# A change to a kernel

A Trainium2 kernel in raw Bass. Each change is traced through the code before it is run; then its result is given, and at the end why.

## The inputs

From the reference program:

~~~python
D_MODEL = 1024
BATCH = 1
SEQ = 512
DEPTH = 1
HG_WIDTH = D_MODEL // 2
HG_HEAD_DIM = 128
HG_HEADS = HG_WIDTH // HG_HEAD_DIM
ML_WIDTH = D_MODEL - HG_WIDTH
ML_V_DIM = 128
ML_HEADS = ML_WIDTH // ML_V_DIM
ML_QK_DIM = ML_V_DIM // 2
D_MIX = HG_WIDTH + ML_WIDTH
CONV_WIDTH = 4
D_FF = 2816
CHUNK = 64
EPS = 1e-6
SPLIT_SIZES = (HG_WIDTH, HG_WIDTH, HG_WIDTH, HG_WIDTH,
               ML_HEADS * ML_QK_DIM, ML_HEADS * ML_QK_DIM,
               ML_WIDTH, ML_WIDTH,
               ML_HEADS, ML_HEADS)
D_IN = 4 * HG_WIDTH + 2 * ML_HEADS * ML_QK_DIM + 2 * ML_WIDTH + 2 * ML_HEADS
PLE_DIM = 256
FFN_RES_WEIGHT = 0.5
NORM_EPS = 1e-6
Q_BLOCK = 128
MLA_HEADS = 8
MLA_NOPE = 64
MLA_ROPE = 32
MLA_QK = MLA_NOPE + MLA_ROPE
MLA_V = 64
Q_LORA = 384
KV_LORA = 256
ROPE_BASE = 10000.0
SB_HEADS = 8
SB_HEAD_DIM = 64
SB_WIDTH = SB_HEADS * SB_HEAD_DIM
MLA_WIDTH = MLA_HEADS * MLA_V
COL_CQ = Q_LORA
COL_CKV = KV_LORA
COL_KROPE = MLA_ROPE
COL_SB = 3 * SB_WIDTH
def setup_inputs(seed=0):
    out = dict(first_inputs(seed))
    for name, value in second_inputs(seed + 1).items():
        if name != "x":
            out[name + "_2"] = value
    return out
def setup_inputs(seed=0):
    import zlib
    import numpy as np
    out = dict(_drawn_inputs(seed))
    spreads = {}
    factors = {'conv_b': 4.801,
     'ffn1_norm_2': 8.0,
     'mix_norm_2': 8.0,
     'q_latent_norm_2': 8.0,
     'kv_latent_norm_2': 8.0,
     'q_head_norm_2': 8.0,
     'k_head_norm_2': 8.0,
     'ffn2_norm_2': 23.198,
     'ple_norm_2': 64.0,
     'p_2': 2.772,
     'w_ple_gate_2': 4.148,
     'w_ple_proj_2': 2.77}
    for name, (base, spread) in spreads.items():
        noise = np.random.default_rng([zlib.crc32(name.encode()), seed]).standard_normal(out[name].shape)
        drawn = base * np.exp(spread * noise) if base else spread * noise
        out[name] = __import__('jax').numpy.asarray(drawn.astype(out[name].dtype))
    for name, factor in factors.items():
        out[name] = (out[name] * factor).astype(out[name].dtype)
    return out
~~~

## The kernel

This version passes the check below. Parts that the changes do not touch are left out, as marked.

~~~python
import numpy as np
import concourse.bass as bass
from concourse import mybir
from concourse.alu_op_type import AluOpType as ALU
F32 = mybir.dt.float32
F32R = mybir.dt.float32r
I32 = mybir.dt.int32
U32 = mybir.dt.uint32
BF16 = mybir.dt.bfloat16
ACT = mybir.ActivationFunctionType
AX = mybir.AxisListType
P = 128
T = 512
# ... lines 14 to 21 left out
CH = 64
NC = T // CH
ML_QK = 64
CONV = 4
AH = 8
NOPE, ROPE, QK, HV = 64, 32, 96, 64
KCQ, KCKV = 3, 2
HALF = KF // 2
SLOT = 1152
RAW, PAIR = 3, 3
NEVER = -1e30
C_ID, C_ONE, C_LE, C_LT, C_NSUF, C_NONE, C_NGT, C_NGE, C_LEVEL = (i * P for i in range(9))
LEVELS = (1, 2, 4, 8, 16, 32)
C_RESET = C_LEVEL + (len(LEVELS) + 1) * CH
C_SEL = C_RESET + T
C_FREQ = C_SEL + HEADS * P
N_CONST = C_FREQ + ROPE // 2
PARAMS = {}
_n = 0
for _name, _w in (("norm_pre", 3 * KD), ("conv_w", CONV * HEADS), ("conv_b", HEADS),
                  ("lb", 2 * HEADS), ("hgrn_norm", HEADS), ("mlstm_norm", HEADS), ("ffn1_norm", KD),
                  ("mix_norm", KD), ("q_latent", KCQ), ("kv_latent", KCKV), ("ffn2_norm", KD), ("ple_norm", KD)):
    PARAMS[_name] = _n
    _n += _w
# ... lines 46 to 51 stand in the diff
    return next(c + j * P - t0 for (n, t0, w, c) in CAUSAL[NT:] if n == i)
SUMMED = [(T, P, 0, 1), (T + P, 2 * T, P, 2), (T + P, 2 * P, T + P, 2), (T + 2 * P, 3 * P, 0, 2),
          (2 * T, 2 * P, T + P, 2), (2 * T + P, 3 * P, 0, 1)]
ROWS = [(3, 0), (2, T), (0, T + 3 * P), (1, 2 * T)]
GATE_AT = 18
LATENT_AT = KF - 2 * (KCQ + KCKV)
LO_AT = 12
FIRST = [4, 5, 6, 7, 0, 1, 2, 3]
FILL = [8, 9, 10, 11, 16, 17, 18, 19, 28, 20, 21, 22, 23, 12, 13, 14, 15, 24, 25, 26, 27]
MIX_ORDER = FIRST + FILL
CHUNKS = ([("ffn1_in", i) for i in range(2 * KF)] + [("ffn1_out", i) for i in range(KF)]
          + [("mix_in", i) for i in MIX_ORDER] + [("mix_out", i) for i in range(KD)]
          + [("ffn2_in", i) for i in range(2 * KF)] + [("ffn2_out", i) for i in range(KF)]
          + [("ffn3_in", i) for i in range(2 * KF)] + [("ffn3_out", i) for i in range(KF)]
          + [("proj_in", i) for i in range(34)] + [(name, i) for i in range(2) for name in ("q_up", "kv_up")]
          + [("branch", i) for i in range(KD)] + [("proj_out", i) for i in range(KD)]
          + [("ffn4_in", i) for i in range(2 * KF)] + [("ffn4_out", i) for i in range(KF)]
          + [("embed", i) for i in range(10)])
NUMBER = {c: n for n, c in enumerate(CHUNKS)}
NORM = {name: n + 1 for n, name in enumerate(("hg", "ml", "ql", "kl"))}
FFN_IN = ("ffn1_in", "ffn2_in", "ffn3_in", "ffn4_in")
FFN_OUT = ("ffn1_out", "ffn2_out", "ffn3_out", "ffn4_out")
CHUNK_BANK = (4, 5, 6, 7)
# ... lines 75 to 84 left out
class Box:
    def __init__(self, nc, a, out):
        self.nc, self.a, self.out = nc, a, out
        at = (nc.sbuf_base + 63) // 64 * 64
        def place(name, cols, dt, offset):
            return nc.alloc_sbuf_tensor_at(name, [P, cols], dt, offset=offset)
        self.const = place("const", N_CONST, F32, at); at += N_CONST * 4 + (-N_CONST * 4) % 64
# ... lines 92 to 95 left out
        for s in range(RAW):
# ... lines 97 to 117 left out
        self.psum = nc.alloc_psum_tensor("psum", [P, 8 * T], F32)
        self.ps = [self.psum[:, b * T:(b + 1) * T] for b in range(8)]
        self.y_ss, self.y_r, self.x_ss, self.x_r = (self.misc[:, NT * n:NT * (n + 1)] for n in range(4))
        self.half = self.misc[:, 16:16 + NT]
        self.eps = self.misc[:, 252:253], self.misc[:, 253:254]
        sem = nc.alloc_semaphore
        self.ident_loaded, self.param_loaded, self.consts_loaded = sem("ident_loaded"), sem("param_loaded"), sem("consts_loaded")
        self.x_loaded = [sem(f"x{t}_loaded") for t in range(NT)]
        self.bias_loaded, self.positions_loaded = sem("bias_loaded"), sem("positions_loaded")
        self.gains_loaded, self.p_loaded, self.stored = sem("gains_loaded"), sem("p_loaded"), sem("stored")
        self.w_landed = [sem(f"w_landed{s}") for s in range(RAW)]
# ... lines 129 to 138 left out
        self.proj_scaled = sem("proj_scaled")
        self.pair_hi, self.pair_lo, self.last_lo = sem("pair_hi"), sem("pair_lo"), sem("last_lo")
        self.qf_taken, self.filled, self.gates_done = sem("qf_taken"), sem("filled"), sem("gates_done")
        self.lb_step, self.lb_exp, self.k_done, self.logf_done = sem("lb_step"), sem("lb_exp"), sem("k_done"), sem("logf_done")
        self.s_zero, self.g_done, self.ends_done = sem("s_zero"), sem("g_done"), sem("ends_done")
        self.expo_in, self.expo, self.level_mul = sem("expo_in"), sem("expo"), sem("level_mul")
        self.scored, self.kept = sem("scored"), sem("kept")
        self.turned, self.turned_copied = sem("turned"), sem("turned_copied")
        self.kv_done, self.state_done = sem("kv_done"), sem("state_done")
        self.hd_out, self.hd_copied, self.hd_sq, self.hd_summed = sem("hd_out"), sem("hd_copied"), sem("hd_sq"), sem("hd_summed")
        self.hd_scaled, self.hd_turned = sem("hd_scaled"), sem("hd_turned")
        self.hd_gated = sem("hd_gated")
        self.conv_step, self.conv_silu = sem("conv_step"), sem("conv_silu")
        self.seq_dve, self.seq_act, self.rows_turned, self.cols_done = sem("seq_dve"), sem("seq_act"), sem("rows_turned"), sem("cols_done")
        self.m_spread, self.decayed = sem("m_spread"), sem("decayed")
        self.qk_product, self.weighed, self.masked = sem("qk_product"), sem("weighed"), sem("masked")
        self.den_step = sem("den_step")
        self.rope_step, self.rope_tables = sem("rope_step"), sem("rope_tables")
        self.lat_sq, self.lat_summed, self.lat_scaled = sem("lat_sq"), sem("lat_summed"), sem("lat_scaled")
        self.lat_hi, self.lat_lo, self.gate_sig = sem("lat_hi"), sem("lat_lo"), sem("gate_sig")
        self.rope_gains_loaded, self.rope_ready = sem("rope_gains_loaded"), sem("rope_ready")
        self.kr_turned, self.kr_step = sem("kr_turned"), sem("kr_step")
        self.up_done, self.head_sq, self.head_summed = sem("up_done"), sem("head_sq"), sem("head_summed")
        self.head_root, self.head_inv, self.head_normed = sem("head_root"), sem("head_inv"), sem("head_normed")
# ... lines 163 to 168 stand in the diff
        self.logits_done, self.row_max, self.neg_max = sem("logits_done"), sem("row_max"), sem("neg_max")
        self.probs_done, self.rs_inv, self.divided = sem("probs_done"), sem("rs_inv"), sem("divided")
        self.p_turned, self.p_copied, self.o_values, self.o_out = sem("p_turned"), sem("p_copied"), sem("o_values"), sem("o_out")
        self.merge_dve, self.merge_hi, self.merge_lo = sem("merge_dve"), sem("merge_hi"), sem("merge_lo")
        self.p_hi, self.p_lo = sem("p_hi"), sem("p_lo")
        self.e_gate, self.e_proj = sem("e_gate"), sem("e_proj")
        self.e_sig, self.e_mul, self.x_final = sem("e_sig"), sem("e_mul"), sem("x_final")
    def cst(self, c, n=P, rows=slice(0, P)):
        return self.const[rows, c:c + n]
    def par(self, name, i, rows=slice(0, P)):
        c = PARAMS[name] + i
        return self.param[rows, c:c + 1]
    def B(self, n):
        return self.big[:, n * 4 * T:(n + 1) * 4 * T]
    def pair(self, name, i):
        n = NUMBER[name, i]
        return n, self.hi[n % PAIR], self.lo[n % PAIR]
def tile(t, i):
    return t[:, i * T:(i + 1) * T]
PRE_GAIN = (("norm_pre", 0), ("norm_pre", KD), ("norm_pre", 2 * KD), ("ffn1_norm", 0), ("mix_norm", 0), ("ffn2_norm", 0), ("ple_norm", 0))
def pre_gain(k, s, t):
    name, first = PRE_GAIN[s]
    return k.par(name, first + t)
# ... lines 192 to 194 left out
    return k.misc[:, 194 + s % 2 * NT:194 + (s % 2 + 1) * NT]
def wait_factors(k, eng, s):
    eng.wait_ge(k.factor_inv, LATE.index(s) + 1)
def wait_stream(k, eng, s, i):
    if s:
        eng.wait_ge(k.x_updated, NT * (s - 1) + i + 1)
    else:
        eng.wait_ge(k.x_loaded[i], 16)
def out_tile(k, i):
    return k.psum[:, OUT_BANK[i] * T:(OUT_BANK[i] + 2) * T]
def wait_out(k, eng, st, i):
    if i < NT - 1:
        eng.wait_ge(k.y_ready, 3 * st + i + 1)
    else:
        eng.wait_ge(k.w_used, NUMBER[LAST_OUT[st]] + 1)
def wait_out_taken(k, eng, st, i):
    eng.wait_ge(k.x_updated, NT * st + i + 1)
def turned_pair(k, p, t):
    return k.psum[:, TURN_BANK[p] * T + 2 * t * P:TURN_BANK[p] * T + 2 * (t + 1) * P]
def pair_of(u, t, p):
    return u[:, t * T + 2 * p * P:t * T + 2 * (p + 1) * P]
def fill_bank(tile_number):
# ... lines 217 to 226 stand in the diff
            sp.wait_ge(k.w_split, 2 * (n - RAW + 1))
        sp.dma_start(k.raw[n % RAW][:, 0:src.shape[-1]], src).then_inc(k.w_landed[n % RAW], 16)
    for n in range(2 * NT):
        h, i = n // NT, n % NT
        c = i * D + h * T
        sp.wait_ge(k.x_final, n + 1)
        sp.dma_start(k.out[:, c:c + T], k.x[:, c:c + T]).then_inc(k.stored, 16)
    sp.wait_ge(k.stored, 16 * 2 * NT)
def pool_split(k, n):
    pool = k.nc.gpsimd
    name, i = CHUNKS[n]
    cols = k.a[name][i].shape[-1]
    raw, hi, lo = k.raw[n % RAW][:, 0:cols], k.hi[n % PAIR][:, 0:cols], k.lo[n % PAIR][:, 0:cols]
    pool.wait_ge(k.w_landed[n % RAW], 16 * (n // RAW + 1))
    if n >= PAIR:
        pool.wait_ge(k.w_used, n - PAIR + 1)
    pool.tensor_scalar(hi, raw, 1.0, 1.0, ALU.mult, ALU.mult).then_inc(k.w_split, 1)
    pool.wait_ge(k.w_split, 2 * n + 1)
    pool.tensor_tensor(lo, raw, hi.bitcast(F32), ALU.subtract).then_inc(k.w_split, 1)
def pool_attend(k):
    pool, H = k.nc.gpsimd, Heads(k)
    def pairs(h):
# ... lines 249 to 251 left out
    for h in range(AH):
        if h < AH - 1:
# ... lines 254 to 259 left out
def gpsimd_program(k):
    pool = k.nc.gpsimd
    spare = NUMBER["branch", 0] + 1
    for n in range(len(CHUNKS)):
        if n == spare:
            pool_attend(k)
            pool.wait_ge(k.soft_summed, AH)
# ... lines 267 to 283 left out
        pe.wait_ge(k.u_lo, 2 * KD * s + 3 + i % 2)
    for place, t in enumerate(FEATURES):
        pe.wait_ge(k.u_lo, 2 * KD * s + KD * p + place + 1)
        m = mm3(pe, k.ps[bank][:, 2 * p * P:2 * (p + 1) * P], hi, lo, slice(t * P, (t + 1) * P),
                pair_of(k.uhi, t, p), pair_of(k.ulo, t, p), place == 0, place == KD - 1)
    if p:
        m.then_inc(k.w_used, 1)
def pe_turn_tile(k, s, i):
    pe = k.nc.tensor
    if s in LATE:
        wait_stream(k, pe, s, i)
    else:
        pe.wait_ge(k.x_diag, i + 1)
    if s and i in (0, 2):
        wait_out_taken(k, pe, s - 1, i + 1)
    for t in range(KD):
        c = TURN_BANK[i // 2] * T + (2 * t + i % 2) * P
        x = x_tile(k, i)[:, t * P:(t + 1) * P]
        if s in LATE:
            m = pe.transpose(k.psum[:, c:c + P], x, k.cst(C_ID))
        else:
            m = pe.matmul(k.psum[:, c:c + P], x, k.diag[:, i * P:(i + 1) * P], start=True, stop=True)
    m.then_inc(k.x_turned, 1)
def pe_enter(k, s, name, c0=0, c1=1):
    pe_turn_tile(k, s, 0)
    pe_turn_tile(k, s, 1)
    pe_turn_tile(k, s, 2)
    if s == 0:
        pe_dense_half(k, s, name, c0, CHUNK_BANK[0], 0)
    pe_turn_tile(k, s, 3)
    if s:
        pe_dense_half(k, s, name, c0, CHUNK_BANK[0], 0)
    pe_dense_half(k, s, name, c1, CHUNK_BANK[1], 0)
    pe_dense_half(k, s, name, c0, CHUNK_BANK[0], 1)
    pe_dense_half(k, s, name, c1, CHUNK_BANK[1], 1)
    if s in LATE:
        pe_spread_factors(k, s)
def pe_spread_factors(k, s):
    pe = k.nc.tensor
    wait_factors(k, pe, s)
    for i in range(NT):
        m = pe.transpose(k.ps[0][:, i * P:(i + 1) * P], factors(k, s)[:, i:i + 1].broadcast_to([P, P]), k.cst(C_ID))
    m.then_inc(k.factor_spread, 1)
def pe_out_tile(k, i, kk, hi, lo, xhi, xlo, h, last):
    pe = k.nc.tensor
    bank, tokens, cols = k.ps[OUT_BANK[i] + h], slice(i * P, (i + 1) * P), slice(h * T, (h + 1) * T)
    pe.matmul(bank, xhi(kk)[:, tokens], hi[:, cols], start=kk == 0, stop=False)
    pe.matmul(bank, xhi(kk)[:, tokens], lo[:, cols], start=False, stop=False)
    return pe.matmul(bank, xlo(kk)[:, tokens], hi[:, cols], start=False, stop=last)
def pe_out(k, st, name, count, xhi, xlo, ready, free, order):
    pe = k.nc.tensor
    for kk in range(count - TAIL):
        n, hi, lo = k.pair(name, kk)
        pe.wait_ge(k.w_split, 2 * n + 2)
        ready(kk)
# ... lines 339 to 376 left out
def pe_turn(k, src, dst_bank, n):
    pe = k.nc.tensor
    for q in range(n):
        m = pe.transpose(k.psum[:, dst_bank * T + q * P:dst_bank * T + (q + 1) * P], src[:, q * P:(q + 1) * P], k.cst(C_ID))
    m.then_inc(k.turned, 1)
def pe_causal_values(pe, out, v, w):
    blocks = sorted(CAUSAL, key=lambda x: (x[0], x[1]))
    for n, (i, t0, width, c) in enumerate(blocks):
        m = pe.matmul(out[:, t0:t0 + width], v(i), w[:, c:c + width], start=n == 0, stop=n == len(blocks) - 1, skip_group_check=True)
    return m
def state(k, c, h):
    at = 8 * T + (c - 1) * HEADS * P if c <= 4 else 24 * T + (c - 5) * HEADS * P
    return k.big[:, at + h * P:at + (h + 1) * P]
class Gated:
    def __init__(self, k):
# ... lines 392 to 395 left out
        self.S = k.scf[:, T:3 * T]
        self.level = lambda n: k.psum[:, n % 2 * 2 * T:(n % 2 + 1) * 2 * T]
# ... lines 398 to 413 left out
def pe_gated_mixer(k):
    pe, g = k.nc.tensor, Gated(k)
    pe.wait_ge(k.consts_loaded, 16)
# ... lines 417 to 421 left out
    def fill(i):
        idx = FILL.index(i)
        if idx < 2:
            pe.wait_ge(k.qf_taken, 5 + idx)
        else:
            wait_filled(k, pe, FILL[idx - 2])
        pe_dense(k, "mix_in", i, fill_bank(i))
# ... lines 429 to 447 left out
    def kv(*chunks):
# ... lines 449 to 452 left out
        for h in range(HEADS):
            for c in chunks:
                rows = slice(c % 2 * CH, (c % 2 + 1) * CH)
                t = slice((h * NT + c // 2) * P, (h * NT + c // 2 + 1) * P)
                m = pe.matmul(k.ps[6 + c % 2][:, h * P:(h + 1) * P], g.kt[rows, t], g.v[rows, t], start=True, stop=True)
                if h == HEADS - 1:
                    m.then_inc(k.kv_done, 1)
    def hgrn_out(h):
# ... lines 461 to 463 left out
        elif h == 0:
# ... lines 465 to 468 left out
        for c in range(NC):
            half, s = slice(c % 2 * CH, (c % 2 + 1) * CH), h * NT + c // 2
            pe.matmul(k.ps[b][half, c // 2 * P:(c // 2 + 1) * P], g.S[half, s * CH:(s + 1) * CH], g.v[half, s * P:(s + 1) * P],
                      start=c < 2, stop=True, skip_group_check=True)
        for c in range(1, NC):
            half = slice(c % 2 * CH, (c % 2 + 1) * CH)
            m = pe.matmul(k.ps[b][half, c // 2 * P:(c // 2 + 1) * P], qe[:, h * T + c * CH:h * T + (c + 1) * CH],
                          state(k, c, h), start=False, stop=True, skip_group_check=True)
        m.then_inc(k.hd_out, 1)
    def logits(h):
        rows = slice((h % 2) * ML_QK, (h % 2 + 1) * ML_QK)
        qh, kh = tile(g.mqk, h // 2)[rows, :], tile(g.mqk, 2 + h // 2)[rows, :]
# ... lines 481 to 487 left out
        pe.matmul(k.ps[3], k.const[0:HEADS, C_SEL + h * P:C_SEL + (h + 1) * P], g.M, start=True, stop=True).then_inc(k.m_spread, 1)
        for (i, t0, n, c) in ML_CAUSAL:
            m = pe.matmul(k.psum[:, c:c + n], kh[:, i * P:(i + 1) * P], qh[:, t0:t0 + n], start=True, stop=True)
        m.then_inc(k.qk_product, 1)
    def values(h):
        E = g.E[h % 2]
        pe.wait_ge(k.masked, h + 1)
        if h:
            pe.wait_ge(k.hd_copied, HEADS + h)
        else:
            pe.wait_ge(k.cols_done, 1)
        for j in range(NT):
            to = out_at(j)
            for i in range(j + 1):
                c = ML_BASE[i] + (j - i) * P
                m = pe.matmul(k.psum[:, to:to + P + 1], E[:, c:c + P], g.mv1(h * NT + i), start=i == 0, stop=i == j)
        m.then_inc(k.hd_out, 1)
    def rows():
        pe.wait_ge(k.seq_act, 4)
        pe.wait_ge(k.hd_copied, 3)
        for n, row in ((0, g.w), (1, g.z)):
            for i in range(NT):
                c = (n * NT + i) * HEADS
                m = pe.transpose(k.ps[6][:, c:c + HEADS], row[:, i * P:(i + 1) * P], k.const[0:HEADS, C_ID:C_ID + HEADS])
        m.then_inc(k.rows_turned, 1)
    def turn_outputs(first, o):
        for h in range(HEADS):
            pe.wait_ge(k.hd_scaled, first + h + 1)
            for i in range(NT):
# ... lines 517 to 524 stand in the diff
    fill(10)
    level(2)
    fill(11)
    level(3)
    fill(16)
    wait_filled(k, pe, 11)
    turn_heads(g.v_in, HEADS)
    level(4)
    kv(0, 1)
    fill(17)
    level(5)
    kv(2, 3)
    fill(18)
    level(6)
    kv(4, 5)
    fill(19)
    kv(6)
    fill(28)
    hgrn_out(0)
    hgrn_out(1)
    fill(20)
    hgrn_out(2)
    hgrn_out(3)
    fill(21)
    fill(22)
    rows()
    fill(23)
# ... lines 552 to 554 left out
    fill(12)
    logits(0)
    fill(13)
    values(0)
    logits(1)
    fill(14)
    values(1)
    logits(2)
    fill(15)
    values(2)
    logits(3)
    fill(24)
# ... lines 567 to 569 left out
    fill(25)
    fill(26)
    fill(27)
# ... lines 573 to 575 left out
    def free(i):
        if i == 0:
            wait_filled(k, pe, FILL[-1])
        elif i == 1:
# ... lines 580 to 588 left out
def pe_attention_mixer(k):
    pe = k.nc.tensor
    pe_enter(k, 4, "proj_in")
    for i in range(2, 34):
        if i >= 4:
            pe.wait_ge(k.proj_scaled, i - 3)
        pe_dense(k, "proj_in", i, CHUNK_BANK[i % 4])
        if i == 8:
            pe_latent_sums(k, 0, KCQ, 0)
        elif i == 11:
            pe_turn_key_rope(k)
        elif i == 12:
            pe_latent_sums(k, KCQ, KCKV, 1)
        elif i == 21:
            pe.wait_ge(k.proj_scaled, 11)
# ... lines 604 to 607 left out
        elif i == 27:
# ... lines 609 to 618 left out
def pe_turn_key_rope(k):
    pe = k.nc.tensor
    pe.wait_ge(k.proj_scaled, KCQ + KCKV + 1)
    x = tile(k.big, KCQ + KCKV)[ROPE_ROWS, :]
    for i in range(NT):
        m = pe.transpose(k.ps[2][:, i * ROPE:(i + 1) * ROPE], x[:, i * P:(i + 1) * P], k.const[ROPE_ROWS, C_ID + NOPE:C_ID + QK])
# ... lines 625 to 627 left out
class Unit:
    def __init__(self, k, u):
        self.is_q, self.g, self.i = u % 2 == 0, u // 8, u % 8 // 2
        self.name = "q_up" if self.is_q else "kv_up"
        self.tiles, self.first = (KCQ, 0) if self.is_q else (KCKV, KCQ)
        self.width = QK if self.is_q else NOPE + HV
        self.normed = QK if self.is_q else NOPE
        self.bank = k.ps[u % 4][:, 0:4 * self.width]
        self.heads = self.bank.rearrange("p (h c) -> p h c", c=self.width)
        self.sq = k.ps[4 + u % 4][:, 0:4 * self.normed]
        at = N_CAUSAL + u % 3 * 4 * QK
# ... lines 639 to 644 left out
        at = (0 if self.is_q else KD * T) + self.g * 4 * T
# ... lines 646 to 648 left out
def wait_up(k, eng, u):
    if u % 8 >= 6:
        eng.wait_ge(k.w_used, NUMBER[Unit(k, u).name, u // 8] + 1)
# ... lines 652 to 676 left out
def pe_make_heads(k):
# ... lines 678 to 680 left out
    pe.wait_ge(k.proj_scaled, 34)
    pe.wait_ge(k.turned_copied, TURNED + 1)
    for u in range(UNITS):
        pe_up(k, u)
        if u >= LAG:
            pe_turn_unit(k, u - LAG)
    pe_turn_unit(k, UNITS - LAG)
def half(h):
    return slice(h % 2 * HV, (h % 2 + 1) * HV)
class Heads:
    def __init__(self, k):
        row = lambda t, n: t[:, n * N_CAUSAL:(n + 1) * N_CAUSAL]
        self.Q = [tile(k.uf, h) for h in range(AH)]
        self.K = [tile(k.uf, KD + h) for h in range(AH)]
        self.v, self.sv = k.B(0), k.big[:, 14 * T:18 * T]
        self.sq, self.sk = [tile(k.big, 6 + n) for n in range(4)], [tile(k.big, 10 + n) for n in range(4)]
        self.probs, turned, *self.z = (row(k.big[:, (KF + LATENT_AT) * T:], n) for n in range(4))
        self.turned = [[(0, N_CAUSAL, turned)], [(0, 2 * T, k.big[:, 4 * T:6 * T]), (2 * T, N_CAUSAL, k.diag[:, 0:N_CAUSAL - 2 * T])]]
        self.z_first = [(0, 2 * T, k.big[:, 4 * T:6 * T]), (2 * T, N_CAUSAL, k.sc[6][:, T // 2:T // 2 + N_CAUSAL - 2 * T])]
        self.soft = [row(k.scf, n) for n in range(2)]
        free = NUMBER["branch", 0] % PAIR
        self.soft_hi, self.soft_lo = k.split_sums[(free + 1) % PAIR][:, :], k.split_sums[(free + 2) % PAIR][:, :]
# ... lines 703 to 708 stand in the diff
        return [(0, N_CAUSAL, self.z[h % 2])] if h else self.z_first
    def z_at(self, h, c, n):
        return next(x[:, c - a:c - a + n] for a, b, x in self.z_pieces(h) if a <= c and c + n <= b)
    def turned_at(self, h, c, n):
        return next(x[:, c - a:c - a + n] for a, b, x in self.turned[h % 2] if a <= c and c + n <= b)
COMPLETE = {4: [0, 4], 5: [5], 6: [1], 7: [6, 2], 8: [7, 3]}
PAIRS = [n for h in sorted(COMPLETE) for n in COMPLETE[h]]
CAUSAL_BLOCKS = sorted(CAUSAL, key=lambda x: (x[0], x[1]))
A0, B0 = 0, 3 * T
# ... lines 718 to 726 stand in the diff
    def stick_logits(h):
        pe.wait_ge(k.probs_done, h)
        pe_stick_logits(k, h)
    def stick_sums(h):
        first = {}
        def add(c, n, lhs, rhs):
            b = c // T
            m = pe.matmul(k.psum[:, B0 + c:B0 + c + n], lhs, rhs, start=b not in first, stop=True, skip_group_check=b in first)
            first[b] = True
            return m
        if h:
            pe.wait_ge(k.p_copied, h)
        else:
            pe.wait_ge(k.masks_done, 5)
            pe.wait_ge(k.head_normed, UNITS)
            pe.wait_ge(k.head_copied, UNITS)
        for part, ready in ((H.soft_hi, k.soft_hi), (H.soft_lo, k.soft_lo)):
            pe.wait_ge(ready, h + 1)
            for c in range(0, N_CAUSAL, T):
                n = min(T, N_CAUSAL - c)
                add(c, n, H.nsuf, part[:, c:c + n])
            for c, first_from, step, blocks in SUMMED:
                if step == 0:
                    rhs = part[:, first_from:first_from + P].unsqueeze(1).broadcast_to([P, blocks, P])
                elif step == P:
# ... lines 752 to 756 left out
    def logits(h):
# ... lines 758 to 763 left out
        for i, c in ROWS:
            n = (i + 1) * P
            pe.matmul(k.psum[:, c:c + n], H.Q[h][0:QK, i * P:(i + 1) * P], H.K[h][0:QK, 0:n], start=True, stop=True)
            m = pe.matmul(k.psum[:, c + n - P:c + n], H.id16, H.ngt16, start=False, stop=True, skip_group_check=True)
            if i in (ROWS[0][0], ROWS[-1][0]):
                m.then_inc(k.logits_done, 1)
    def transpose(h):
        pe.wait_ge(k.divided, h + 1)
        if h < AH - 1:
            pe.wait_ge(k.z_added, h + 1)
        for i, c in ROWS:
            for j in range(i + 1):
                to = turned_bank(h) + causal_column(j, i)
                m = pe.transpose(k.psum[:, to:to + P], H.probs[:, c + j * P:c + (j + 1) * P], k.cst(C_ID))
        m.then_inc(k.p_turned, 1)
    def values(h, m):
# ... lines 780 to 783 left out
        if m is not None:
            pe.wait_ge(k.p_copied, m + 1)
            if 0 < m < AH - 1:
                pe.wait_ge(k.o_out, m)
        last = len(CAUSAL_BLOCKS) - 1
        for n, (i, t0, width, c) in enumerate(CAUSAL_BLOCKS):
            if h is not None:
                v = H.sv[:, ((h // 2) * NT + i) * P + h % 2 * HV:((h // 2) * NT + i) * P + (h % 2 + 1) * HV]
                z = pe.matmul(k.ps[7][half(h), t0:t0 + width], v, H.z_at(h, c, width), start=n == 0, stop=n == last, skip_group_check=True)
            if m is not None:
                v = H.v[:, (m * NT + i) * HV:(m * NT + i + 1) * HV]
                o = pe.matmul(softmax_out(k, m)[:, t0:t0 + width], v, H.turned_at(m, c, width), start=n == 0, stop=n == last, skip_group_check=True)
# ... lines 796 to 804 left out
    for h in range(1, AH):
# ... lines 806 to 811 left out
    stick_sums(AH - 1)
    transpose(AH - 1)
    values(None, AH - 2)
    values(AH - 1, AH - 1)
def softmax_out(k, m):
    return k.ps[6][half(m), :] if m < AH - 1 else k.ps[5][half(0), :]
def turned_bank(h):
    return B0 if h < AH - 1 else A0
def pe_merge(k):
    pe = k.nc.tensor
    for j in range(KD):
        n, hi, lo = k.pair("branch", j)
# ... lines 824 to 827 left out
        else:
            pe.wait_ge(k.p_copied, AH)
        for kk in (4, 5, 6, 0, 1, 2, 7, 3):
            part, t = kk // 4, kk % 4
            if j == 0:
                pe.wait_ge(k.pair_hi, KD + PAIRS.index(kk) + 1)
                if kk in COMPLETE[AH]:
                    pe.wait_ge(k.last_lo, COMPLETE[AH].index(kk) + 1)
# ... lines 836 to 841 left out
    def free(i):
        if i == 0:
            pe.wait_ge(k.o_out, AH)
        elif i == 1:
            pe.wait_ge(k.z_out, AH)
            pe.wait_ge(k.o_out, AH)
# ... lines 848 to 851 left out
def pe_embed(k):
# ... lines 853 to 886 left out
    for i in range(NT):
        pe_turn_tile(k, 6, i)
    pe.wait_ge(k.u_lo, 2 * KD * 6 + 4)
    gate(0, 0, (0, 1))
    gate(0, 1, (0, 1))
    gate(0, 0, (2, 3))
    gate(0, 1, (2, 3))
    for c in (2, 3):
        gate(0, c, range(NT))
    proj(0)
    for c in range(4):
        gate(1, c, range(NT))
    proj(1)
def tensor_program(k):
    k.nc.tensor.wait_ge(k.ident_loaded, 16)
    pe_ffn(k, 0, 0)
    pe_gated_mixer(k)
    pe_ffn(k, 1, 2)
    pe_ffn(k, 2, 3)
    pe_attention_mixer(k)
    pe_ffn(k, 3, 5)
    pe_embed(k)
def act_load(k):
    act, a = k.nc.scalar, k.a
    act.dma_start(k.const[:, 0:P], a["const"][:, 0:P]).then_inc(k.ident_loaded, 16)
    act.dma_start(x_tile(k, 0), a["x"][:, 0:D]).then_inc(k.x_loaded[0], 16)
    act.dma_start(k.param[:, :], a["param"]).then_inc(k.param_loaded, 16)
    for i in (2, 3):
        act.dma_start(x_tile(k, i), a["x"][:, i * D:(i + 1) * D]).then_inc(k.x_loaded[i], 16)
    act.dma_start(k.const[:, P:], a["const"][:, P:]).then_inc(k.consts_loaded, 16)
def act_root(k, name, t):
    act = k.nc.scalar
    act.wait_ge(k.norm_var, NORM[name])
    act.activation(t, t, ACT.Sqrt).then_inc(k.norm_root, 1)
def act_post_gain(k, st):
    k.nc.scalar.dma_start(k.post[:, :], k.a["post_gain"][st:st + 1, :].broadcast_to([P, D])).then_inc(k.post_loaded, 16)
def act_square_x(k, s, i):
    act = k.nc.scalar
    wait_stream(k, act, s, i)
    if s or i:
        act.wait_ge(k.x_squared, NT * s + i)
    act.activation(k.junk[:, :], x_tile(k, i), ACT.Square, accum_out=k.x_ss[:, i:i + 1]).then_inc(k.x_squared, 1)
def act_root_x(k, s, i):
    act = k.nc.scalar
    act.wait_ge(k.x_squared, NT * s + i + 1)
    act.activation(k.x_r[:, i:i + 1], k.x_ss[:, i:i + 1], ACT.Sqrt, bias=k.eps[0], scale=1.0 / D).then_inc(k.x_root, 1)
def act_diag(k, i):
    act = k.nc.scalar
    act.wait_ge(k.x_inv, i + 1)
    act.activation(k.diag[:, i * P:(i + 1) * P], k.cst(C_ID), ACT.Copy, scale=k.x_r[:, i:i + 1]).then_inc(k.x_diag, 1)
def act_roots(k, s):
    act = k.nc.scalar
    act.wait_ge(k.x_squared, NT * (s + 1))
    act.activation(factors(k, s), k.x_ss, ACT.Sqrt, bias=k.eps[0], scale=1.0 / D).then_inc(k.factor_root, 1)
def act_copy_factors(k, s):
    act = k.nc.scalar
# ... lines 943 to 950 left out
def act_hi(k, s, p, places=range(KD)):
    act = k.nc.scalar
    for n in places:
# ... lines 954 to 956 left out
        elif n >= 2:
            act.wait_ge(k.u_lo, 2 * KD * s + KD * p + n - 1)
        act.activation(pair_of(k.uhi, t, p), turned_pair(k, p, t), ACT.Copy, scale=pre_gain(k, s, t)).then_inc(k.u_hi, 1)
def act_start(k):
    act = k.nc.scalar
    act.preload_act_table(ACT.Sqrt)
    act.wait_ge(k.eps_set, 1)
    act.wait_ge(k.param_loaded, 16)
    act_square_x(k, 0, 0)
    act_hi(k, 0, 0)
    act_hi(k, 0, 1)
    for i in range(1, NT):
        act_square_x(k, 0, i)
    act_roots(k, 0)
    act_copy_factors(k, 0)
# ... lines 972 to 987 left out
        square_y(2)
        if s not in LATE:
            act_diag(k, 0)
        square_x(1)
        square_y(3)
        if s not in LATE:
            act_diag(k, 1)
        square_x(2)
        if s not in LATE:
            act_diag(k, 2)
            square_x(3)
            act_diag(k, 3)
    else:
        for i in range(NT - 1):
            square_x(i)
    act_hi(k, s, 0)
    act_hi(k, s, 1)
    if s in LATE:
        square_x(3)
        act_roots(k, s)
        if s < 6:
            act_copy_factors(k, s)
def act_ffn(k, f, s):
    act = k.nc.scalar
    if s == 0:
        act_post_gain(k, 0)
        act_start(k)
    elif s == 2:
        act.wait_ge(k.t_done, 2 * NT)
        act_post_gain(k, 2)
    elif f == 2:
        act.wait_ge(k.t_done, 3 * NT)
        act.dma_start(k.misc[:, 204:204 + NT].bitcast(I32), k.a["positions"]).then_inc(k.positions_loaded, 16)
        act.dma_start(k.sc[6][:, 0:2 * ROPE], k.a["rope_gains"].broadcast_to([P, 2 * ROPE])).then_inc(k.rope_gains_loaded, 16)
    for i in range(KF):
        sg, hm = k.sc[1 + i % 2][:, :], k.sc[3 + i % 2][:, :]
        act.wait_ge(k.gate_scaled, KF * f + i + 1)
        act.activation(sg, sg, ACT.Silu).then_inc(k.silu_done, 1)
        act.wait_ge(k.multiplied, KF * f + i + 1)
        act.copy(tile(k.hhi, i), hm).then_inc(k.hid_hi, 1)
        if f == 2 and i == 8:
            act_rope_tables(k)
    if f == 3:
        act.wait_ge(k.hid_hi, KF * (f + 1))
        act.wait_ge(k.hid_lo, KF * (f + 1))
        act.dma_start(k.scf[:, 3 * T:5 * T], k.a["p"]).then_inc(k.p_loaded, 16)
    act_out(k, s)
def act_gated_mixer(k):
    act, g, m = k.nc.scalar, Gated(k), k.misc
    H = HEADS
    act.dma_start(m[0:H, 128:130], k.a["gate_bias"]).then_inc(k.bias_loaded, 16)
    act.wait_ge(k.consts_loaded, 16)
    lb, rest, e = m[:, 44:48], m[:, 48:52], m[:, 36:44]
    def first(n, function):
        i = FIRST[n]
        act.wait_ge(k.w_used, NUMBER["mix_in", i] + 1)
        act.activation(tile(k.big, i), k.ps[CHUNK_BANK[n % 4]], function).then_inc(k.qf_taken, 1)
    def take(i, function=None):
        act.wait_ge(k.w_used, NUMBER["mix_in", i] + 1)
# ... lines 1047 to 1049 left out
        elif i in (12, 24):
# ... lines 1051 to 1129 left out
    act.copy(g.mv, k.psum[:, 0:4 * T].rearrange("p (n v) -> p n v", v=P)).then_inc(k.turned_copied, 1)
    take(12)
    act.wait_ge(k.cols_done, 1)
    def decay(h):
# ... lines 1134 to 1137 left out
        for i, t0, n, c in ML_CAUSAL:
            col = m[:, 64 + i * H + h:64 + i * H + h + 1]
            a = act.activation(E[:, c:c + n], k.ps[3][:, t0:t0 + n], ACT.Exp, bias=col, scale=-1.0)
# ... lines 1141 to 1169 left out
def act_attention_mixer(k):
    act = k.nc.scalar
    def latent_squares(first, count):
        for n in range(count):
            act.wait_ge(k.proj_scaled, first + n + 1)
# ... lines 1175 to 1182 left out
    def gate(i):
        act.wait_ge(k.proj_scaled, i + 1)
# ... lines 1185 to 1195 left out
    for i in range(21, 34):
# ... lines 1197 to 1199 left out
        elif i == 28:
            act.wait_ge(k.turned, TURNED + 1)
            act.copy(k.big[:, 14 * T:18 * T], k.psum[:, 0:4 * T]).then_inc(k.turned_copied, 1)
# ... lines 1203 to 1214 left out
def act_make_heads(k):
# ... lines 1216 to 1221 left out
        bias = k.eps[0] if U.is_q else k.misc[:, 26 + U.i:27 + U.i]
        act.activation(U.r, U.r, ACT.Sqrt, bias=bias, scale=1.0 / QK).then_inc(k.head_root, 1)
    def out(u):
        U = Unit(k, u)
        act.wait_ge(k.head_turned, u + 1)
        if u == 0:
            act.wait_ge(k.gains_loaded, 16)
        act.activation(U.out, U.turned, ACT.Copy, scale=U.gain).then_inc(k.head_copied, 1)
    for u in range(UNITS):
        U = Unit(k, u)
        if u >= LAG + 1:
            out(u - LAG - 1)
            act.wait_ge(k.head_copied, u - LAG)
        wait_up(k, act, u)
        act.activation(U.sq.rearrange("p (h c) -> p h c", c=U.normed), U.heads[:, :, 0:U.normed], ACT.Square).then_inc(k.head_sq, 1)
        if not U.is_q:
            act.copy(U.v, U.heads[:, :, NOPE:NOPE + HV]).then_inc(k.v_copied, 1)
        root(u)
    act_soft_hi(k, 0)
    for u in range(UNITS - LAG - 1, UNITS):
        out(u)
def act_stick_first(k):
    act, H = k.nc.scalar, Heads(k)
    s = H.soft[0]
    act.preload_act_table_set("natural_log_exp_and_others")
    act.wait_ge(k.z_logits, 1)
    act.wait_ge(k.lat_lo, KCQ + KCKV)
    act.wait_ge(k.lat_summed, KCQ + KCKV)
    act.wait_ge(k.kr_turned, 1)
    for a, b, x in H.z_first:
        m = act.copy(x, k.psum[:, A0 + a:A0 + b])
    m.then_inc(k.z_copied, 1)
    act.wait_ge(k.z_copied, 1)
    for a, b, x in H.z_first:
        m = act.activation(s[:, a:b], x, ACT.Abs)
    m.then_inc(k.z_act, 1)
    act.wait_ge(k.z_act, 1)
    act.activation(s, s, ACT.Exp, scale=-1.0).then_inc(k.z_act, 1)
    act.wait_ge(k.z_act, 2)
    act.activation(s, s, ACT.Ln, bias=1.0).then_inc(k.z_act, 1)
def act_soft_hi(k, h):
    act, H = k.nc.scalar, Heads(k)
    act.wait_ge(k.soft_dve, h + 1)
    if h:
        act.wait_ge(k.soft_summed, h)
    else:
        act.wait_ge(k.w_used, NUMBER["branch", 0])
    act.copy(H.soft_hi, H.soft[h % 2]).then_inc(k.soft_hi, 1)
def act_attend(k):
    act, H = k.nc.scalar, Heads(k)
    def stick_logits(h):
        s, zh = H.soft[h % 2], H.z[h % 2]
        act.wait_ge(k.z_logits, h + 1)
        if h >= 2:
            act.wait_ge(k.z_values, h - 1)
        act.copy(zh, k.psum[:, 0:N_CAUSAL]).then_inc(k.z_copied, 1)
        act.wait_ge(k.z_copied, h + 1)
        if h >= 2:
            act.wait_ge(k.soft_lo, h - 1)
        else:
            act.wait_ge(k.head_turned, UNITS)
        act.activation(s, zh, ACT.Abs).then_inc(k.z_act, 1)
        act.wait_ge(k.z_act, 3 * h + 1)
        act.activation(s, s, ACT.Exp, scale=-1.0).then_inc(k.z_act, 1)
        act.wait_ge(k.z_act, 3 * h + 2)
        act.activation(s, s, ACT.Ln, bias=1.0).then_inc(k.z_act, 1)
    def exponents(h):
        act.wait_ge(k.neg_max, h + 1)
        if h:
            act.wait_ge(k.p_turned, h)
        for n, (i, c) in enumerate(ROWS):
            x = h * NT + i
            a = act.activation(H.probs[:, c:c + (i + 1) * P], k.psum[:, c:c + (i + 1) * P], ACT.Exp,
                               bias=H.nb[:, x:x + 1], scale=QK ** -0.5, accum_out=H.rs[:, x:x + 1])
        a.then_inc(k.probs_done, 1)
    def weigh(h):
        act.wait_ge(k.z_added, h + 1)
        for a, b, x in H.z_pieces(h):
# ... lines 1300 to 1316 left out
    for h in range(1, AH):
# ... lines 1318 to 1321 left out
        if h == AH - 1:
            divide(h)
        pairs(h)
    weigh(AH - 1)
    pairs(AH)
def act_embed(k):
    act = k.nc.scalar
    act.wait_ge(k.p_loaded, 16)
    at = k.scf[:, 3 * T:5 * T]
    for t in range(2):
        act.copy(tile(k.hhi, t), tile(at, t)).then_inc(k.p_hi, 1)
    for h in range(2):
        for i in range(NT):
            if i < NT - 1:
                act.wait_ge(k.e_gate, 3 * h + i + 1)
            else:
                act.wait_ge(k.w_used, NUMBER["embed", 5 * h + 3] + 1)
# ... lines 1339 to 1365 left out
def dve_factors(k, s):
# ... lines 1367 to 1369 left out
    if s in (3, 5):
        wait_factors(k, dve, s)
        dve.tensor_scalar(k.half, factors(k, s), 0.5, None, ALU.mult).then_inc(k.factor_half, 1)
# ... lines 1373 to 1394 left out
def dve_update(k, st, i):
# ... lines 1396 to 1403 left out
    else:
# ... lines 1405 to 1407 left out
        scale = k.half[:, i:i + 1] if OUT_FACTOR[st] == 0.5 else OUT_FACTOR[st]
# ... lines 1409 to 1434 left out
def dve_ffn(k, f, s):
# ... lines 1436 to 1438 left out
    for i in range(KF):
        sg, hm = k.sc[1 + i % 2][:, :], k.sc[3 + i % 2][:, :]
        dve.wait_ge(k.w_used, NUMBER[FFN_IN[f], 2 * i] + 1)
# ... lines 1442 to 1444 left out
        dve.wait_ge(k.w_used, NUMBER[FFN_IN[f], 2 * i + 1] + 1)
# ... lines 1446 to 1454 left out
        elif f == 2 and i == 10:
# ... lines 1456 to 1458 left out
def dve_gated_mixer(k):
    dve, g, m = k.nc.vector, Gated(k), k.misc
    H = HEADS
    dve.wait_ge(k.bias_loaded, 16)
    dve.wait_ge(k.consts_loaded, 16)
    q, kk, logf, G, S = g.q, g.kk, g.logf, g.G, g.S
# ... lines 1465 to 1491 left out
    def exponents(n):
# ... lines 1493 to 1500 left out
        elif n > 3:
# ... lines 1502 to 1517 left out
    def keep(n):
# ... lines 1519 to 1523 left out
        mask = k.cst(C_LEVEL + n * CH, CH).bitcast(U32).unsqueeze(1).broadcast_to([P, 4 * NT, CH])
# ... lines 1525 to 1570 left out
    ones = k.const[0:H, C_ONE:C_ONE + 1].broadcast_to([H, T])
# ... lines 1572 to 1624 left out
    def weigh(h):
# ... lines 1626 to 1628 left out
        dve.scalar_tensor_tensor(out=E[:, 0:N_CAUSAL], in0=E[:, 0:N_CAUSAL], scalar=1.0, in1=k.psum[:, 0:N_CAUSAL],
# ... lines 1630 to 1635 left out
    def ml_taken(h):
        dve.wait_ge(k.hd_out, H + h + 1)
        both = k.psum[:, 6 * T:8 * T].rearrange("p (b t) -> p b t", b=2)[:, :, 0:2 * (P + 1)].rearrange("p b (j v) -> p b j v", v=P + 1)
# ... lines 1639 to 1691 left out
def dve_rope_tables(k, part):
# ... lines 1693 to 1710 left out
    elif part == 1:
# ... lines 1712 to 1740 left out
def dve_attention_mixer(k):
# ... lines 1742 to 1752 left out
    for i in range(34):
        dve.wait_ge(k.w_used, NUMBER["proj_in", i] + 1)
        dve.scalar_tensor_tensor(out=tile(k.big, i), in0=k.ps[CHUNK_BANK[i % 4]], scalar=HV ** -0.5 if 6 <= i < 10 else 1.0,
                                 in1=k.diag[:, :], op0=ALU.mult, op1=ALU.mult).then_inc(k.proj_scaled, 1)
# ... lines 1757 to 1759 left out
        elif i == 10:
            latent(1, "q_latent", 1)
            latent(2, "q_latent", 2)
        elif i == 13:
            dve_key_rope(k)
        elif i == 15:
            dve_masks(k)
        elif i == 17:
            latent_norm("kl", KCQ, KCKV, 1)
            latent(3, "kv_latent", 0)
        elif i == 18:
            latent(4, "kv_latent", 1)
        elif i == 25:
# ... lines 1773 to 1782 left out
    sums, bias = k.misc[:, 22:26], k.misc[:, 26:30]
# ... lines 1784 to 1799 left out
def dve_masks(k):
    dve, H = k.nc.vector, Heads(k)
    for to, c in ((H.id16, C_ID), (H.ngt16, C_NGT), (H.nge16, C_NGE)):
        dve.tensor_copy(to, k.cst(c)).then_inc(k.masks_done, 1)
def dve_make_heads(k):
    dve, H, f = k.nc.vector, Heads(k), ROPE // 2
    def sums(u):
        U = Unit(k, u)
        dve.wait_ge(k.head_sq, u + 1)
        dve.tensor_reduce(U.r, U.sq.rearrange("p (h c) -> p h c", c=U.normed), AX.X, ALU.add).then_inc(k.head_summed, 1)
# ... lines 1810 to 1842 left out
def dve_softplus(k, h):
    dve, H = k.nc.vector, Heads(k)
# ... lines 1845 to 1849 left out
def dve_attend(k):
    dve, H = k.nc.vector, Heads(k)
    def add_sums(h):
        dve.wait_ge(k.soft_summed, h + 1)
        for a, b, x in H.z_pieces(h):
            m = dve.tensor_tensor(x, x, k.psum[:, B0 + a:B0 + b], ALU.add)
        m.then_inc(k.z_added, 1)
    def maxima(h):
        dve.wait_ge(k.logits_done, 2 * h + 1)
        for n, (i, c) in enumerate(ROWS):
# ... lines 1860 to 1862 left out
            d = dve.tensor_reduce(H.mx[:, x:x + 1], k.psum[:, c:c + (i + 1) * P], AX.X, ALU.max)
# ... lines 1864 to 1867 left out
    def turned(h):
# ... lines 1869 to 1871 left out
        for a, b, x in H.turned[h % 2]:
            d = dve.tensor_copy(x[:, 0:b - a], k.psum[:, turned_bank(h) + a:turned_bank(h) + b])
        d.then_inc(k.p_copied, 1)
    def stick_out(h):
        dve.wait_ge(k.z_values, h + 1)
        dve.tensor_copy(H.o[4 + h // 2][half(h), :], k.ps[7][half(h), :]).then_inc(k.z_out, 1)
    def mla_out(h):
        dve.wait_ge(k.o_values, h + 1)
        dve.tensor_copy(H.o[h // 2][half(h), :], softmax_out(k, h)).then_inc(k.o_out, 1)
# ... lines 1881 to 1887 left out
    def last_pairs():
        for n in COMPLETE[AH]:
# ... lines 1890 to 1894 left out
    for h in range(1, AH):
# ... lines 1896 to 1904 left out
    add_sums(AH - 1)
    turned(AH - 1)
    mla_out(AH - 2)
    stick_out(AH - 1)
    mla_out(AH - 1)
    last_pairs()
def dve_merge(k):
    dve = k.nc.vector
    dve.wait_ge(k.gate_sig, 16)
    for j in range(KD):
        x, y, b = k.sc[j % 2][:, :], k.sc[2 + j % 2][:, :], 2 * (j % 2)
        dve.wait_ge(k.w_used, NUMBER["branch", j] + 1)
# ... lines 1917 to 1923 left out
def dve_embed(k):
    dve = k.nc.vector
    dve.wait_ge(k.p_loaded, 16)
    at = k.scf[:, 3 * T:5 * T]
# ... lines 1928 to 1930 left out
    for h in range(2):
        for i in range(NT):
# ... lines 1933 to 1936 left out
            else:
                dve.wait_ge(k.w_used, NUMBER["embed", 5 * h + 4] + 1)
# ... lines 1939 to 1967 left out
def embed(gate, proj):
    halves = []
    for h in range(2):
        cols = slice(h * T, (h + 1) * T)
        rows = np.concatenate([gate[:, cols], proj[:, cols]]).reshape(-1, 2, P, T)
        halves.append(rows.transpose(0, 2, 1, 3).reshape(-1, P, 2 * T))
# ... lines 1974 to 1978 left out
def proj_in(w):
# ... lines 1980 to 1989 left out
def constants():
# ... lines 1991 to 2001 left out
    c[:, C_LEVEL:C_LEVEL + CH] = key == query
    for n, h in enumerate(LEVELS):
        c[:, C_LEVEL + (n + 1) * CH:C_LEVEL + (n + 2) * CH] = (key // (2 * h) == query // (2 * h)) & (key % (2 * h) < h) & (query % (2 * h) >= h)
# ... lines 2005 to 2010 left out
def layout(i):
# ... lines 2012 to 2020 left out
    return {
        "const": constants(),
# ... lines 2023 to 2030 left out
        "proj_in": proj_in(f["w_in_2"][0]),
# ... lines 2032 to 2035 left out
        "branch": np.concatenate([lhs_tiles(f["w_branch_mla_2"][0]), lhs_tiles(f["w_branch_sb_2"][0])], axis=2),
# ... lines 2037 to 2052 left out
~~~

## The check

Each version is built for the chip and then run in the instruction-level simulator with its race detector on. The run must end, and the outputs must be finite and agree with the reference within bounds. A version can fail by a data race, a semaphore race, a deadlock, NaN or inf, wrong values, a read of memory that it has not written, or a refusal by the build. The simulator fills memory that was never written with NaN and refuses most reads of bytes that still belong to an earlier tile.

## Change 1, to the kernel above

~~~diff
--- before.py
+++ after.py
@@ -46,6 +46,7 @@
 N_PARAM = _n
 CAUSAL = [(i, i * P, P, i * P) for i in range(NT)] + [(0, P, 3 * P, T), (2, 3 * P, P, T + 3 * P), (1, 2 * P, 2 * P, 2 * T)]
 N_CAUSAL = 2 * T + 2 * P
+STICK = [(0, CAUSAL[5]), (1, CAUSAL[6]), (0, CAUSAL[0]), (1, CAUSAL[4]), (0, CAUSAL[1]), (0, CAUSAL[2]), (0, CAUSAL[3])]
 def causal_column(i, j):
     if i == j:
         return i * P
@@ -163,6 +164,7 @@
         self.head_rot, self.head_roped = sem("head_rot"), sem("head_roped")
         self.head_turned, self.head_copied, self.v_copied = sem("head_turned"), sem("head_copied"), sem("v_copied")
         self.masks_done = sem("masks_done")
+        self.other_done = [sem(f"other_done{n}") for n in range(2)]
         self.z_logits, self.z_copied, self.z_act, self.soft_dve = sem("z_logits"), sem("z_copied"), sem("z_act"), sem("soft_dve")
         self.soft_hi, self.soft_lo, self.soft_summed = sem("soft_hi"), sem("soft_lo"), sem("soft_summed")
         self.z_added, self.z_weights, self.z_values, self.z_out = sem("z_added"), sem("z_weights"), sem("z_values"), sem("z_out")
@@ -217,10 +219,23 @@
     return 4 + FILL.index(tile_number) % 2
 def wait_filled(k, eng, tile_number):
     eng.wait_ge(k.filled, FILL.index(tile_number) + 1)
+def sync_other_half(k, h):
+    sp, H = k.nc.sync, Heads(k)
+    sp.wait_ge(k.proj_scaled, 11 + h // 2)
+    if h >= 2:
+        sp.wait_ge(k.z_logits, h - 1)
+    sp.dma_start(H.other_q[half(h + 1), :], H.sq[h // 2][half(h), :]).then_inc(k.other_done[h % 2], 16)
+    sp.dma_start(H.other_k[half(h + 1), :], H.sk[h // 2][half(h), :]).then_inc(k.other_done[h % 2], 16)
 def sync_program(k):
     sp = k.nc.sync
     for n, (name, i) in enumerate(CHUNKS):
         src = k.a[name][i]
+        if n == NUMBER["proj_in", 18]:
+            sync_other_half(k, 0)
+            sync_other_half(k, 1)
+        elif n == NUMBER["branch", 0] + 1 + RAW:
+            for h in range(2, AH):
+                sync_other_half(k, h)
         if n == 1:
             sp.dma_start(x_tile(k, 1), k.a["x"][:, D:2 * D]).then_inc(k.x_loaded[1], 16)
         if n >= RAW:
@@ -517,8 +532,8 @@
                 m = pe.transpose(k.ps[h][:, i * P:(i + 1) * P], tile(o, h)[:, i * P:(i + 1) * P], k.cst(C_ID))
             m.then_inc(k.hd_turned, 1)
     fill(8)
+    fill(9)
     level(0)
-    fill(9)
     pe.wait_ge(k.level_mul, 2)
     turn_heads(g.item(KEYS_ITEM), 0)
     level(1)
@@ -703,6 +718,7 @@
         self.mx, self.nb, self.rs = (k.misc[:, c:c + AH * NT] for c in (96, 130, 162))
         masks = k.sc[5][:, :].bitcast(BF16)
         self.id16, self.ngt16, self.nge16 = (masks[:, n * P:(n + 1) * P] for n in range(3))
+        self.other_q, self.other_k = k.const[:, C_LEVEL:C_LEVEL + T], k.const[:, C_LEVEL + T:C_LEVEL + 2 * T]
         self.nsuf, self.none = k.sums_lhs[:, 0:P], k.sums_lhs[:, P:2 * P]
         self.o = self.sk + self.sq
     def z_pieces(self, h):
@@ -718,9 +734,12 @@
 def pe_stick_logits(k, h):
     pe, H = k.nc.tensor, Heads(k)
     pe.matmul(k.psum[:, A0:A0 + T], H.id16, H.nge16.unsqueeze(1).broadcast_to([P, NT, P]), start=True, stop=False, skip_group_check=True)
-    for i, t0, n, c in CAUSAL:
-        m = pe.matmul(k.psum[:, A0 + c:A0 + c + n], H.sk[h // 2][half(h), i * P:(i + 1) * P], H.sq[h // 2][half(h), t0:t0 + n],
-                      start=c in (T, 2 * T), stop=True, skip_group_check=True)
+    pe.wait_ge(k.other_done[h % 2], 32 * (h // 2 + 1))
+    own, other = half(h), half(h + 1)
+    for far, (i, t0, n, c) in STICK:
+        keys, queries, rows = (H.other_k, H.other_q, other) if far else (H.sk[h // 2], H.sq[h // 2], own)
+        m = pe.matmul(k.psum[:, A0 + c:A0 + c + n], keys[rows, i * P:(i + 1) * P], queries[rows, t0:t0 + n],
+                      start=c >= T, stop=True, skip_group_check=True)
     m.then_inc(k.z_logits, 1)
 def pe_attend(k):
     pe, H = k.nc.tensor, Heads(k)
~~~

### Trace

1. Hunks in order.
   - `STICK`: seven blocks of `CAUSAL`, each with a flag for which half it uses.
   - Two semaphores, `other_done[0..1]`.
   - `sync_other_half`: SBUF-to-SBUF DMAs on the sync queue. `sync_program` calls it for h=0,1 before chunk proj_in 18, and for h=2..7 before chunk branch0+1+RAW.
   - `fill(9)` moves above `level(0)`.
   - `other_q`/`other_k`: views on `const` columns from C_LEVEL.
   - `pe_stick_logits`: a wait, a new block order, operands from two halves, and `start=c >= T`.

2. Shapes. With NT=4, CAUSAL[0..3] are the diagonals at c=0,128,256,384. [4]=(0,128,384,c=512), [5]=(2,384,128,c=896), [6]=(1,256,256,c=1024). STICK order is 5 own, 6 other, 0 own, 4 other, 1, 2, 3 own. All seven appear once, so coverage is complete.

3. Do the start flags destroy anything? Bank 0: the id16 matmul has start=True over 512 columns. Blocks 0..3 have c<512, so start=False and they add onto the mask, as intended. Bank 2: only block 6, start=True. Bank 1: block 5 starts and writes 896..1023. Block 4 then starts again, clearing the bits of the whole bank, and writes 512..895. The Trainium skill's PSUM page says that `first_mm` clears bits and not data, so block 5's result stays readable. Would a later start=False write in bank 1 need those bits? No matmul follows there in this function, and `stick_sums` writes from B0=1536, bank 3 onward. The later softmax `logits(h)` matmuls begin with start=True per row. The values hold.

4. Could two row tiles write one bank at once? Own and other rows are different 64-row groups, and that page warns that different row tiles may not share a bank at the same time. Block 5 (own, 128 columns) and block 6 (other, 256) use banks 1 and 2. Block 0 (own) uses bank 0. Block 4 (other) uses bank 1, but it must first follow block 6 through the same rows. Block 6 starts no earlier than block 5 and streams twice as many columns, so block 5 has ended before block 4 starts. Blocks 1, 2, 3 are own rows in bank 0, beside block 4 in bank 1. The id16 matmul uses all rows, and blocks 5 and 6 need those rows free. Between block 0 and id16 in bank 0 there is now a further own-row matmul. No same-bank overlap appears.

5. Operand halves. For h=0, the DMA source is `H.sq[0][0:64]` and the destination `other_q[64:128]`. PE reads `rows=other`=64:128 of both views. For h=1, source 64:128, destination 0:64, read 0:64. Keys and queries of a block share the same rows. Column slices are within 512. Source and destination are both [64,512]. `const` is F32. The declaration of `big` is left out, but its tiles are transposed against the F32 identity with no cast.

6. What lived in the new bytes? C_LEVEL=1024, so the views cover columns 1024..2047. C_RESET=1472, C_SEL=1984, C_FREQ=1984+512=2496. The level masks, the reset row and the first 64 columns of C_SEL are overwritten. The frequency table at 2496 is untouched, and C_NGT/C_NGE end at 1024, so `dve_masks` still reads good data. The printed readers of the level masks and C_SEL are `keep` and the mLSTM `logits`, both in the gated mixer. C_RESET has no printed reader. The first DMA waits `proj_scaled >= 11`, an increment DVE makes in the second layer, after waiting on PE's `w_used`. Both DVE's mask reads and PE's C_SEL reads lie far behind that chain. The kernel runs once, so the constants are not needed again.

7. Are the DMA sources ready? sq[h//2] is tile 6+h//2 and sk[h//2] is tile 10+h//2. `proj_scaled` reaches i+1 after tile i, so tile 10 gives 11 and tile 13 gives 14. The wait `11 + h // 2` gives 11 for h=0,1 and 14 for h=6,7. Both tiles are covered.

8. Are they overwritten too early? `H.o = self.sk + self.sq`: `mla_out(h)` writes sk[h//2] half(h), and `stick_out(h)` writes sq[h//2] half(h). These are exactly the rows DMA h reads. `stick_out(h)` follows `z_values` for h, which follows z_logits for h, which follows `other_done`. The direct PE read of sk half(h) had to precede `mla_out(h)` already, and PE waits for the DMA before that read. Head h±1 touches the other half.

9. Reuse of the destination. Head h+2 lands where head h was. For h=2 the queue waits z_logits >= 1, for h=5 >= 4, for h=7 >= 6: in each case head h-2 is complete. The increment sits on the last matmul, block 3, while the last reader of the copies is block 4. MATMULs complete in program order by the TensorE page, so that increment covers block 4.

10. Semaphore counts. Each head adds 16+16. PE waits 32 for h=0,1, 64 for h=2,3, and 128 for h=6,7. Can DMAs of head h+2 fill head h's count? They are issued only after z_logits for h, hence after PE passed its wait. Two DMAs share the semaphore within a head, but the wait is for their full total of 32. No ambiguous value remains.

11. Deadlock at the first place. SP, before loading proj_in 18, blocks until proj_scaled 11, which needs only chunks 0..10. Those loads were issued long before. If the omitted branch at i==21 issues head 0's logits, both DMAs sit ahead of chunk 18 on SP. No cycle.

12. Deadlock at the second place. The block comes before chunk branch0+4. Chunk branch0+3 needs w_split for branch0, which Pool finishes before `pool_attend`, since `spare` is branch0+1. Chunk branch0+4 would wait for the split of branch0+1, and that lies behind `pool_attend` anyway. So SP is free during attention. h=2 finds z_logits 1; h=3 needs head 1's logits, fed by the early DMA; h=4 needs head 2's, fed just before. This continues to h=7 needing 6. Progress never requires a later SP item.

13. `fill(9)` before `level(0)`. Its index is 1, so it waits `qf_taken >= 6` and writes bank 5. FIRST's n=5 used CHUNK_BANK[1]=5, and its take is the sixth increment, so the bank is free of that tile. `level(0)` uses banks 0 and 1. Chunk order 8, 9 agrees with MIX_ORDER, and Pool's split of 9 needs no level. Could ACT's sixth take depend on `level(0)`? The ACT body is left out, but level scoring needs the q tiles that `first` produces. `fill(10)` still waits for tile 8's `filled`. The body of `level` and the lines before `fill(8)` are also left out; no printed line makes bank 5 depend on level 0.

14. Builder. The names resolve when called; the DMAs move F32 between SBUF views; the matmul operands share start rows, and `skip_group_check` is kept. No SBUF is added.

15. Weighing. The riskiest new access is the DMA overwrite of `other_q`/`other_k` while an earlier head may be reading. `sp.wait_ge(k.z_logits, h - 1)` closes it, with `pe.wait_ge(k.other_done[h % 2], 32 * (h // 2 + 1))` on the reading side. The moved fill is the remaining doubt because of unseen lines. The forecast is that the version passes.

Verdict before the run: it passes the check (chance of passing: 88 in 100).

### Result

The version failed with a data race.

~~~text
PsumBankConflict: PSUM bank conflict (core 0): PE WRITE(psum) and the earlier PE WRITE(psum) both use PSUM bank 1, partitions 0-31, and nothing orders them: the earlier instruction is PE instruction #7055 and engine PE is only synchronized with PE instructions through #6981. PSUM collision: two Tensor Engine matmuls from different row tiles (stationary operands at SBUF partitions 0 and 64, tiling mode 64x128) write the same PSUM bank quadrant (partitions 0-127 and 0-127) without ordering. The PE array runs different row tiles of one tiling mode concurrently; on trn2 this is NRT error 1004 (PSUM_COLLISION) at 4 or more fp32 columns per matmul and silently wrong sums at 1-2 columns.
Prior Instruction I-10573 :  PE Matmult wait:S[other_done0]>=32 out=[dt.float32@psum_set+896:[[4096, 128], [1, 128]]] in=[dt.float32@work_83_set+3456:[[22528, 64], [1, 128]], dt.float32@work_83_set+5376:[[22528, 64], [1, 128]]] start_tensor_calc=True stop_tensor_calc=True tile_size=(64, 128) tile_position=(0, 0) 
Current Instruction I-10576 :  PE Matmult out=[dt.float32@psum_set+512:[[4096, 128], [1, 384]]] in=[dt.float32@const_49_set+161920:[[2512, 64], [1, 384]], dt.float32@const_49_set+162304:[[2512, 64], [1, 128]]] start_tensor_calc=True stop_tensor_calc=True tile_size=(64, 128) tile_position=(64, 0) 
~~~

## Trying a fix

The prior write, I-10573 at `psum_set+896`, is block 5 of `STICK`: flag 0, own rows, `tile_position=(0, 0)`. The current write, I-10576 at +512, is block 4: flag 1, other rows, `tile_position=(64, 0)`. Both columns lie in bank 1 (512 to 1023). Queue order does not order two row tiles, and trace step 4 put a guess about stream lengths in its place. The flags `(0, CAUSAL[5])` and `(1, CAUSAL[4])` in `STICK` set it off. A repair can give every bank a single half or put a wait or an explicit drain between the halves. One half per bank needs no wait and keeps the two halves alternating: blocks 4 and 5 take the other half, block 6 in bank 2 takes the own half. Bank 0 already holds own-row blocks only, after the full-row mask.

~~~diff
--- before.py
+++ after.py
@@ -47,5 +47,5 @@
 CAUSAL = [(i, i * P, P, i * P) for i in range(NT)] + [(0, P, 3 * P, T), (2, 3 * P, P, T + 3 * P), (1, 2 * P, 2 * P, 2 * T)]
 N_CAUSAL = 2 * T + 2 * P
-STICK = [(0, CAUSAL[5]), (1, CAUSAL[6]), (0, CAUSAL[0]), (1, CAUSAL[4]), (0, CAUSAL[1]), (0, CAUSAL[2]), (0, CAUSAL[3])]
+STICK = [(1, CAUSAL[5]), (0, CAUSAL[6]), (0, CAUSAL[0]), (1, CAUSAL[4]), (0, CAUSAL[1]), (0, CAUSAL[2]), (0, CAUSAL[3])]
 def causal_column(i, j):
     if i == j:
~~~

Bank 1 now gets both of its blocks from one row tile, bank 2 has one block, and the 64-row blocks of bank 0 share the own half. No count, space or start flag changes; block 4 still clears only the bits of block 5, not its data. The last reader of the copies is still block 4, before the increment on block 3. A later fault in the DMA traffic or the left-out waits between heads could still be hidden, but a pass is likely. Chance of passing: 87 in 100.

The patched version passed the check.

The run confirms that one row half per bank removes the collision; the patched version was not run on a chip. It cures the fault without an added wait. The halves do not strictly alternate, as the text before the patch has it: the order is now other, own, own, other, own, own, own. It gives up the even split: own rows now stream 768 columns and the other half 512, where each had 640. Making block 4 an own block would also give bank 1 one half. The moved `fill(9)` is not tested alone.

## Why change 1 failed

The deciding rule is in the Trainium skill's PSUM page: different row tiles may not write one bank at the same time, and software must order them. Before the change every block read `half(h)`, so all the blocks of a head used one row tile and queue order was enough. The page's measured collisions on trn2 are for accesses that overlap in time. Here blocks 6 and 0 come between the pair, so an actual overlap is not shown.

The trace in hindsight. Step 4 had the right rule and named both blocks and their banks, then dismissed the pair: "Block 6 starts no earlier than block 5 and streams twice as many columns, so block 5 has ended before block 4 starts." That is a duration estimate where an ordering was needed. Its closing "No same-bank overlap appears" carried the estimate into the forecast. A table of bank and row half per `STICK` entry shows the mixed bank at once.

Step 15 carries the error on by ranking the DMA overwrite as the riskiest access and leaving the mixed bank out. Step 3's account of the start flags holds, as do the column figures of step 6. Step 9 relies on program-order completion, which the TensorE page supports, and the patched version passes with that single increment on block 3.

To carry over. When a change splits matmuls between SBUF partition halves, list row tile and PSUM bank for each one. If two row tiles of one tiling mode write the same PSUM bank quadrant, require an explicit ordering and do not accept column counts as one.
